# A change to a kernel

A Trainium2 kernel in raw Bass. Each change is traced through the code before it is run; then its result is given, and at the end why.

## The inputs

From the reference program:

~~~python
D_MODEL = 1024
BATCH = 1
SEQ = 1024
DEPTH = 1
DEC_BATCH = 8
DEC_SEQ = 4
PAST_LEN = 8192
PAGE_SIZE = 128
D_A = D_MODEL // 2
H_A = 4
DK = D_A // H_A
DV = D_A // H_A
D_B = D_MODEL - D_A
POOL_WINDOWS = (2, 4, 8, 16)
POOL_GROUP = D_B // len(POOL_WINDOWS)
POOL_HIST = max(POOL_WINDOWS) - 1
D_MIX = D_A + D_B
D_IN = 4 * D_A + D_B
CHUNK = 64
N_EXPERTS = 32
TOP_K = 4
D_FF = 1024
SWIGLU_LIMIT = 7.0
SWIGLU_ALPHA = 1.702
EPS = 1e-6
kernel_name = "hymba_hgrn2_pool_moe_adaln_step"
_drawn_inputs = setup_inputs
def setup_inputs(seed: int = 0) -> dict:
    key = jax.random.key(seed)
    ks = jax.random.split(key, 24)
    f32 = jnp.float32
    nrm = lambda k, shp, s: jax.random.normal(k, shp, f32) * s
    return {
        "x_prompt": nrm(ks[0], (BATCH, SEQ, D_MODEL), 1.0),
        "x_sample": nrm(ks[1], (DEC_BATCH, DEC_SEQ, D_MODEL), 1.0),
        "state_hgrn": nrm(ks[2], (DEPTH, DEC_BATCH, H_A, DK, DV), 0.5),
        "state_pool": nrm(ks[3], (DEPTH, DEC_BATCH, POOL_HIST, D_B), 1.0),
        "c_prompt": nrm(ks[4], (BATCH, D_MODEL), 1.0),
        "c_sample": nrm(ks[5], (DEC_BATCH, D_MODEL), 1.0),
        "w_ada": nrm(ks[6], (DEPTH, D_MODEL, 6 * D_MODEL), 0.5 * D_MODEL ** -0.5),
        "b_ada": nrm(ks[7], (DEPTH, 6 * D_MODEL), 0.02),
        "norm1": 1.0 + nrm(ks[8], (DEPTH, D_MODEL), 0.02),
        "norm2": 1.0 + nrm(ks[9], (DEPTH, D_MODEL), 0.02),
        "w_in": nrm(ks[10], (DEPTH, D_MODEL, D_IN), D_MODEL ** -0.5),
        "lower_bounds": nrm(ks[11], (DEPTH + 1, D_A), 0.5),
        "hgrn_norm": 1.0 + nrm(ks[12], (DEPTH, H_A, DV), 0.02),
        "w_pool": nrm(ks[13], (DEPTH, len(POOL_WINDOWS), POOL_GROUP, POOL_GROUP), POOL_GROUP ** -0.5),
        "pool_scale": 1.0 + nrm(ks[14], (DEPTH, D_B), 0.1),
        "w_out": nrm(ks[15], (DEPTH, D_MIX, D_MODEL), D_MIX ** -0.5),
        "w_router": nrm(ks[16], (DEPTH, D_MODEL, N_EXPERTS), D_MODEL ** -0.5),
        "b_router": nrm(ks[17], (DEPTH, N_EXPERTS), 0.01),
        "w_gu": nrm(ks[18], (DEPTH, N_EXPERTS, D_MODEL, 2 * D_FF), D_MODEL ** -0.5),
        "b_gu": nrm(ks[19], (DEPTH, N_EXPERTS, 2 * D_FF), 0.02),
        "w_down": nrm(ks[20], (DEPTH, N_EXPERTS, D_FF, D_MODEL), D_FF ** -0.5),
        "b_down": nrm(ks[21], (DEPTH, N_EXPERTS, D_MODEL), 0.02),
        "final_norm": 1.0 + nrm(ks[22], (D_MODEL,), 0.02),
    }
def setup_inputs(seed=0):
    import zlib
    import numpy as np
    out = dict(_drawn_inputs(seed))
    spreads = {}
    factors = {'norm1': 3.156,
     'norm2': 3.0,
     'hgrn_norm': 5.531,
     'b_router': 20.056,
     'b_gu': 8.0,
     'b_down': 42.403,
     'final_norm': 7.897}
    for name, (base, spread) in spreads.items():
        noise = np.random.default_rng([zlib.crc32(name.encode()), seed]).standard_normal(out[name].shape)
        drawn = base * np.exp(spread * noise) if base else spread * noise
        out[name] = __import__('jax').numpy.asarray(drawn.astype(out[name].dtype))
    for name, factor in factors.items():
        out[name] = (out[name] * factor).astype(out[name].dtype)
    return out
~~~

## The kernel

This version passes the check below. Parts that the changes do not touch are left out, as marked.

~~~python
from contextlib import ExitStack
import concourse.bass as bass
from concourse import mybir
F32 = mybir.dt.float32
F32R = mybir.dt.float32r
I32 = mybir.dt.int32
U32 = mybir.dt.uint32
ALU = mybir.AluOpType
ACT = mybir.ActivationFunctionType
AX = mybir.AxisListType.X
P = 128
D = 1024
KT = D // P
H = 4
HW = H * P
# ... lines 16 to 28 left out
FF = 1024
FT = FF // P
# ... lines 31 to 33 left out
ITEM = P
TAILS = (32, 64)
TAIL = max(TAILS)
REGION = 12 * ITEM
SLOTS = E * REGION
# ... lines 39 to 41 left out
IDLE = 1 + len(TAILS)
# ... lines 43 to 56 left out
def mixing(nc, a, scratch, out, keep):
    s = Signals(nc, "mix")
    with ExitStack() as ctx:
# ... lines 60 to 97 left out
        S = sb("S", [P, HW])
# ... lines 99 to 119 left out
        im = {n: f[:, j * E:(j + 1) * E] for j, n in enumerate(("m", "t", "cum", "le", "lem", "hot"))}
# ... lines 121 to 141 left out
        T0, T1, L0, L1, X0, X1, X2, X3 = (ctx.enter_context(nc.psum_tensor(n, [P, 512], F32))
# ... lines 143 to 158 left out
        def _(sp):
# ... lines 160 to 189 left out
            def store(t):
# ... lines 191 to 195 left out
                sp.sem_inc(s["met"], 1)
# ... lines 197 to 250 left out
        def _(pe):
# ... lines 252 to 264 left out
            def transpose_h(t, T):
                for half, bank in enumerate((T0, T1)):
# ... lines 267 to 273 left out
            def columns(bank, first, m, T, name):
                if m == 0:
                    pe.wait_ge(s[f"w_in{first // HW}"], 16)
                for kt in range(KT):
                    last = pe.matmul(bank[:, m * T:(m + 1) * T], w_in[:, kt, first + m * P:first + (m + 1) * P],
# ... lines 279 to 281 left out
            def rows(bank, first, T, name):
                pe.wait_ge(s[f"w_in{first // HW}"], 16)
                for kt in range(KT):
                    last = pe.matmul(bank[0:T, :], hT[:, kt * T:(kt + 1) * T], w_in[:, kt, first:first + HW],
                                     start=(kt == 0), stop=(kt == KT - 1))
                last.then_inc(s[name], 1)
            def project_fq(m, T):
                bank, first, name = ((X0, HW, "f_mm"), (X1, 0, "q_mm"))[m // H]
                columns(bank, first, m % H, T, name)
# ... lines 291 to 366 left out
            def project_out(t, T):
# ... lines 368 to 370 left out
                for n, bank in enumerate((X0, X1)):
# ... lines 372 to 379 left out
            def route(t, T):
                for half, bank in enumerate((T0, T1)):
# ... lines 382 to 474 left out
        def _(act):
# ... lines 476 to 481 left out
            def norm(src, T, col, done, tag):
# ... lines 483 to 485 left out
                act.activation(rs[0:T, col:col + 1], ss[0:T, col:col + 1], ACT.Sqrt, scale=1.0 / D, bias=eps[0:T, :]).then_inc(s["root" + tag], 1)
# ... lines 487 to 535 left out
            def norm_o(t, T):
# ... lines 537 to 543 left out
                act.activation(rs[0:T, 2:2 + H], ss[0:T, 2:2 + H], ACT.Sqrt, scale=1.0 / P, bias=eps[0:T, :]).then_inc(s["rooto"], 1)
# ... lines 545 to 547 left out
            def soften(t, T):
                act.wait_ge(s["nmax"], t + 1)
                act.activation(sm[0:T, 1:5], top[0:T, 0:TOPK], ACT.Exp, bias=sm[0:T, 0:1], accum_out=sm[0:T, 5:6]).then_inc(s["etop"], 1)
# ... lines 551 to 645 left out
        def _(dve):
# ... lines 647 to 689 left out
            def levels(t, T, blocks):
                n, base = H * T, t * LV
                def take(i):
# ... lines 693 to 695 left out
                    dve.sem_inc(s["met"], 1)
# ... lines 697 to 700 left out
                for i, B in enumerate(blocks):
# ... lines 702 to 734 left out
            def residual(t, T):
                dve.wait_ge(s["xr_in"], t * 16 + 16)
                dve.wait_ge(s["h2_out"], t * 16 + 16)
                for j, bank in enumerate((X0, X1)):
# ... lines 739 to 757 left out
            def choose(t, T):
                done = t + 1
                dve.wait_ge(s["lg"], done)
                dve.sem_inc(s["met"], 1)
# ... lines 762 to 829 left out
            dve.sem_inc(s["h2_out"], 16)
            dve.sem_inc(s["slotc_free"], 1)
# ... lines 832 to 963 left out
        def _(pool):
# ... lines 965 to 967 left out
            def levels(t, T, blocks):
                n = H * T
                for i, B in enumerate(blocks):
# ... lines 971 to 974 left out
            def keys(t, T):
                pool.wait_ge(s["f"], t + 1)
                pool.sem_inc(s["met"], 1)
# ... lines 978 to 988 left out
            def windows(t, T, nb, src):
# ... lines 990 to 996 left out
                for g, w in enumerate(WINDOWS):
# ... lines 998 to 1005 left out
                    pool.sem_inc(s["met"], 1)
# ... lines 1007 to 1016 left out
            def carry(t):
                pool.wait_ge(s["pool_d"], t + 1)
                pool.sem_inc(s["met"], 1)
# ... lines 1020 to 1023 left out
            def list_slots(t, T):
                pool.wait_ge(s["slotc"], t + 1)
                pool.sem_inc(s["met"], 1)
# ... lines 1027 to 1029 left out
            def listed(t):
                pool.wait_ge(s["listed"], 64 * t + 64)
                pool.sem_inc(s["slotc_free"], 1)
# ... lines 1033 to 1100 left out
            for g, w in enumerate(WINDOWS):
# ... lines 1102 to 1105 left out
            pool.sem_inc(s["carried"], 1)
# ... lines 1107 to 1116 left out
                tile(t, P)
            tile(TILES - 1, NS)
            t, T, n = TILES, NS, H * NS
            levels(t, T, BLOCKS_S)
            decay_q(t, T)
            pool.wait_ge(s["pool_mm"], t)
            windows(t, T, NB, vxs)
            pool.wait_ge(s["g_mm"], t + 1)
            pool.memset(Qz, 0.0).then_inc(s["c0"], 1)
            pool.wait_ge(s["v"], t + 1)
            for j in range(NB):
                last = pool.tensor_scalar(Vz[:, j, :], v[0:NS, :], seqmask[:, j:j + 1], 0.0, ALU.mult, ALU.add)
            last.then_inc(s["Vz"], 1)
            pool.wait_ge(s["c0"], 8)
            pool.wait_ge(s["qb"], t + 1)
            for j in range(NB):
                last = pool.tensor_copy(Qz.rearrange("p (h b t) -> p h b t", h=H, b=NB)[:, :, j, j * TS:(j + 1) * TS],
                                        qb[:, 0:n].rearrange("p (h t) -> p h t", h=H)[:, :, j * TS:(j + 1) * TS])
            last.then_inc(s["Qz"], 1)
            list_slots(t - 1, P)
            listed(t - 1)
            list_slots(t, T)
            pool.wait_ge(s["listed"], 64 * (TILES + 1))
    s.clear()
def experts(nc, a, scratch, keep):
    s = Signals(nc, "moe")
    GU, GRAINS, RING = 2 * KT, 3 * KT, 8
    ORDER = [(kt, b) for kt in range(4) for b in range(2)] + [(kt, b) for b in range(2) for kt in range(4, KT)]
    TAILED = {6: (0, 1, 2), 11: (3, 4, 5, 6, 7)}
    FREED = [max(ORDER.index((kt, 1)), *(q for q, kts in TAILED.items() if kt in kts)) + 1 for kt in range(KT)]
    DN = KT // 2
    with ExitStack() as ctx:
        def sb(name, shape, dt=F32):
            return ctx.enter_context(nc.sbuf_tensor(name, shape, dt))
        def ps(name):
            return ctx.enter_context(nc.psum_tensor(name, [P, 512], F32))
        raw = [sb(f"raw{c}", [P, 2, 1024]) for c in range(KT + DN)]
        hi = [sb(f"hi{j}", [P, 2, 512], F32R) for j in range(RING)]
        lo = [sb(f"lo{j}", [P, 2, 512], F32R) for j in range(RING)]
        table = sb("table", [1, (ITEMS + 2) * 3], I32)
        identm = keep["ident"]
        bgu = sb("bgu", [P, 2 * FF], F32R)
        eye = sb("eye", [P, E])
        sel = sb("sel", [P, P], F32R)
        idx = sb("idx", [P, 3], I32)
        spark = sb("spark", [1, 2])
        nxt = sb("nxt", [P, 3], I32)
        now = sb("now", [P, 3], I32)
        idx_t = sb("idx_t", [P, 3], I32)
        nxt_t = sb("nxt_t", [P, 3], I32)
        idx_u = sb("idx_u", [P, 3], I32)
        nxt_u = sb("nxt_u", [P, 3], I32)
        now_u = sb("now_u", [P, 3], I32)
        now_t = sb("now_t", [P, 3], I32)
        xg_t = sb("xg_t", [TAIL, D])
        xs_t = sb("xs_t", [P, KT * TAIL])
        xg = sb("xg", [P, D])
        xs = sb("xs", [P, KT, 2, P], F32R)
        sig, pair = sb("sigm", [P, 512]), sb("pair", [P, FF])
        gate, up = pair[:, 0:512], pair[:, 512:1024]
        act1 = sb("actm", [P, FF])
        aT = sb("aT", [P, FT, 2, P], F32R)
        y = act1
        act_t = act1[:, 512:1024]
        pg = [[ps(f"pg{u}{b}") for b in range(2)] for u in range(2)]
        py = [ps("py0"), ps("py1")]
        pt = [ps("pt0"), ps("pt1")]
        block = ctx.enter_context(nc.Block())
        gu_view = a["w_gu"][0].rearrange("e (k p) n -> e k p n", p=P)
        dn_view = a["w_down"][0].rearrange("e (k p) n -> e p k n", p=P)
        def field(eng, i, c, top):
            return eng.value_load(table[0:1, bass.ds(i * 3 + c, 1)], min_val=0, max_val=top)
        def rounds(eng, body):
            with eng.Fori(0, ITEMS // BLOCK) as block:
                with eng.If(field(eng, block * BLOCK, 0, IDLE) < IDLE):
                    with eng.Fori(block * (BLOCK // GROUP), block * (BLOCK // GROUP) + BLOCK // GROUP) as group:
                        with eng.If(field(eng, group * GROUP, 0, IDLE) < IDLE):
                            with eng.Fori(group * GROUP, group * GROUP + GROUP) as i:
                                cls = field(eng, i, 0, IDLE)
                                with eng.If(cls < IDLE):
# ... lines 1197 to 1204 stand in the diff
                    with eng.If(cls < 2):
                        body(i, TAILS[0])
                    with eng.Else():
                        body(i, TAILS[1])
            rounds(eng, choose)
        def chunk(q):
            return ORDER[q][0] if q < GU else KT + (q - GU) // 2
        def part(T, u):
            return slice(None) if T == TAILS[0] else u
        def per_group(T):
            return T * FF // P
        def aT_t(T):
            return xs_t[:, 0:KT * T].rearrange("p (c t) -> p c t", t=P)
        def grain(q):
            if q < GU:
                return raw[chunk(q)][:, :, ORDER[q][1] * 512:(ORDER[q][1] + 1) * 512]
            return raw[chunk(q)][:, q % 2, :].rearrange("p (u n) -> p u n", u=2)
        def wait_used(eng, i, q):
            if q < GRAINS - 1:
                eng.wait_ge(s["used"], i * (GRAINS - 1) + q + 1)
            else:
                eng.wait_ge(s["y_mm1"], i + 1)
        @block.sync
        def _(sp):
            sp.dma_start(table[:, :], scratch["table"].rearrange("i c -> (i c)").unsqueeze(0)).then_inc(s["table"], 16)
            for half in range(2):
                sp.dma_start(raw[KT + DN - 1][half * E:(half + 1) * E, :, :].rearrange("e u n -> e (u n)"), a["b_gu"][0]).then_inc(s["b_in"], 16)
            sp.wait_ge(s["table"], 16)
            def load(e, c):
                if c < KT:
                    dst, src = raw[c][:, :, :].rearrange("p u n -> p (u n)"), gu_view[bass.ds(e, 1), c].rearrange("o p n -> (o p) n")
                else:
                    dst, src = raw[c][:, :, :], dn_view[bass.ds(e, 1), :, 2 * (c - KT):2 * (c - KT) + 2, :].rearrange("o p k n -> (o p) k n")
                sp.dma_start(dst, src).then_inc(s[f"raw{c}"], 16)
            e0 = field(sp, 0, 1, E - 1)
            for c in range(KT + DN):
                if c == KT + DN - 1:
                    sp.wait_ge(s["bgu"], 1)
                load(e0, c)
            def reload(i, e_next, c):
                if c < KT:
                    wait_used(sp, i, FREED[c] - 1)
                else:
                    wait_used(sp, i, GU + 2 * (c - KT) + 1)
                load(e_next, c)
            def item(i):
                e_next = field(sp, i + 1, 1, E - 1)
                for c in range(RING // 2):
                    reload(i, e_next, c)
                with sp.If(field(sp, i + 1, 0, IDLE) < IDLE):
                    for c in range(RING // 2, KT + DN):
                        reload(i, e_next, c)
            each_item(sp, item)
        @block.gpsimd
        def _(pool):
            pool.wait_ge(s["table"], 16)
            def load_slots(item):
                first = field(pool, item, 2, SLOTS - ITEM - TAIL)
                pool.dma_start(idx[:, :], scratch["slots"][bass.ds(first, P), :]).then_inc(s["idx"], 16)
                for T, rows in zip(TAILS, (idx_t, idx_u)):
                    for g in range(P // T):
                        pool.dma_start(rows[g * T:(g + 1) * T, :], scratch["slots"][bass.ds(first + P, T), :]).then_inc(s["idx"], 16)
            def gather(item):
                pool.wait_ge(s["idx"], item * 112 + 112)
# ... lines 1269 to 1274 stand in the diff
                pool.wait_ge(s["xg"], item * 16 + 16)
                pool.wait_ge(s["xg_t"], item * 16 + 16)
                pool.sem_inc(s["met"], 1)
                pool.tensor_copy(nxt[:, :], idx[:, :])
                pool.tensor_copy(nxt_t[:, :], idx_t[:, :])
                pool.tensor_copy(nxt_u[:, :], idx_u[:, :]).then_inc(s["nxt"], 1)
                pool.wait_ge(s["nxt"], item + 1)
# ... lines 1282 to 1292 stand in the diff
                pool.tensor_copy(now[:, :], nxt[:, :])
# ... lines 1294 to 1299 stand in the diff
                    pool.sem_inc(s["met"], 1)
                    pool.indirect_dma_start(scratch["acc"][:, :], bass.IndirectOffsetOnAxis(ap=now_u[0:tail, 1:2], axis=0),
                                            pair[0:tail, :], None, compute_op=ALU.add).then_inc(s["y_out"], 16)
                pool.wait_ge(s["y0"], i + 2)
                pool.wait_ge(s["y1"], i + 2)
                pool.sem_inc(s["met"], 1)
                pool.indirect_dma_start(scratch["acc"][:, :], bass.IndirectOffsetOnAxis(ap=now[:, 1:2], axis=0),
                                        y[:, :], None, compute_op=ALU.add).then_inc(s["y_out"], 16 if tail else 32)
                with pool.If(field(pool, i + 1, 0, IDLE) == IDLE):
                    pool.wait_ge(s["y_out"], i * 32 + 64)
                    pool.wait_ge(s["idx"], i * 112 + 336)
                    pool.sem_inc(s["met"], 1)
            per_class(pool, item)
        @block.tensor
        def _(pe):
            def transpose_rows(item, half):
                if half == 0:
                    pe.wait_ge(s["xg"], item * 16 + 16)
                else:
                    pe.wait_ge(s["xlo"], item * 2 + 1)
                for c in range(4):
                    last = pe.transpose(pt[1][:, c * P:(c + 1) * P], xg[:, (half * 4 + c) * P:(half * 4 + c + 1) * P], identm[:, :])
                last.then_inc(s["x_ps"], 1)
            def transpose_act(i, b):
                pe.wait_ge(s["act"], i * 2 + b + 1)
                for c in range(4):
                    last = pe.transpose(pt[0][:, c * P:(c + 1) * P], act1[:, (b * 4 + c) * P:(b * 4 + c + 1) * P], identm[:, :])
                last.then_inc(s["aT_ps"], 1)
            def down_hi(kt, n):
                q = GU + kt
                pe.matmul(py[n][:, :], aT[:, kt, 0, :], hi[q % RING][:, n, :], start=(kt == 0), stop=False)
                pe.matmul(py[n][:, :], aT[:, kt, 0, :], lo[q % RING][:, n, :], start=False, stop=False)
            def down_lo(kt, n):
                return pe.matmul(py[n][:, :], aT[:, kt, 1, :], hi[(GU + kt) % RING][:, n, :], start=False, stop=(kt == KT - 1))
            def tail_rows(i, T):
                pe.wait_ge(s["xg_t"], i * 16 + 16)
                pe.sem_inc(s["met"], 1)
                for kt in range(KT):
                    last = pe.transpose(pt[0][:, kt * T:(kt + 1) * T], xg_t[0:T, kt * P:(kt + 1) * P], identm[0:T, 0:T])
                last.then_inc(s["xt_ps"], 1)
            def tail_bias(T):
                W = per_group(T)
                for u in range(W // 256):
                    for g in range(P // T):
                        pe.matmul(py[u][g * T:(g + 1) * T, :], sel[:, 0:T].bitcast(F32),
                                  bgu[:, :].rearrange("e (u n) -> e u n", u=2)[:, part(T, u), g * W:(g + 1) * W].bitcast(F32), start=True, stop=False)
            def tail_up(kt, T):
                W = per_group(T)
                for u in range(W // 256):
                    for g in range(P // T):
                        last = pe.matmul(py[u][g * T:(g + 1) * T, :], xs_t[:, kt * T:(kt + 1) * T], raw[kt][:, part(T, u), g * W:(g + 1) * W],
                                         start=False, stop=(kt == KT - 1))
                return last
            def tail_act(i, T):
                pe.wait_ge(s["act_t"], i + 1)
                for c in range(per_group(T) // P):
                    last = pe.transpose(pg[0][0][:, c * P:(c + 1) * P], act_t[:, c * P:(c + 1) * P], identm[:, :])
                last.then_inc(s["aTt_ps"], 1)
            def tail_down(kt, T):
                W = per_group(T)
                g, c = kt // (W // P), kt % (W // P)
                for n in range(P // T):
# ... lines 1362 to 1385 stand in the diff
                        pe.wait_ge(s["y1"], i + 1)
                        pe.sem_inc(s["met"], 1)
                        tail_bias(tail)
                    if tail:
                        for k in TAILED.get(q, ()):
# ... lines 1391 to 1402 stand in the diff
                transpose_rows(i + 1, 0)
# ... lines 1404 to 1433 stand in the diff
                        down_hi(kt, n)
                        last = down_lo(kt, n)
                        if n and kt == KT - 2:
                            last.then_inc(s["used"], 1)
                    last.then_inc(s[f"y_mm{n}"], 1)
            pe.wait_ge(s["table"], 16)
# ... lines 1440 to 1446 stand in the diff
                act.wait_ge(s[f"raw{chunk(q % GRAINS)}"], (i + q // GRAINS) * 16 + 16)
                if q >= RING:
                    wait_used(act, i, q - RING)
                act.activation(hi[q % RING][:, :, :], grain(q % GRAINS), ACT.Copy).then_inc(s["hi"], 1)
            def rows_hi(item, half):
                act.wait_ge(s["x_ps"], item * 2 + half + 1)
                act.activation(xs[:, half * 4:half * 4 + 4, 0, :], pt[1][:, :].rearrange("p (k t) -> p k t", k=4), ACT.Copy).then_inc(s["xhi"], 1)
            def squash(i, b):
                act.wait_ge(s["gate"], i * 2 + b + 1)
                act.activation(sig[:, :], gate[:, :], ACT.Sigmoid, scale=ALPHA).then_inc(s["sig"], 1)
            def act_cols(i, b):
                act.wait_ge(s["aT_ps"], i * 2 + b + 1)
                act.activation(aT[:, b * 4:b * 4 + 4, 0, :], pt[0][:, :].rearrange("p (k t) -> p k t", k=4), ACT.Copy).then_inc(s["aT"], 1)
            def item(i, tail):
                act.activation(spark[:, 1:2], spark[:, 0:1], ACT.Sigmoid)
                if tail:
                    act.wait_ge(s["xt_ps"], i + 1)
                    act.activation(xs_t[:, 0:KT * tail], pt[0][:, 0:KT * tail], ACT.Copy).then_inc(s["xt"], 1)
                for q in range(RING, GU + 3):
                    split_hi(i, q)
                if not tail:
                    for name in ("xt", "sig_t", "aT_t", "y_t"):
                        act.sem_inc(s[name], 1)
                if tail:
                    act.wait_ge(s["gate_t"], i + 1)
                    act.activation(sig[:, 0:per_group(tail)], gate[:, 0:per_group(tail)], ACT.Sigmoid, scale=ALPHA).then_inc(s["sig_t"], 1)
                squash(i, 0)
                for q in range(GU + 3, GU + 5):
                    split_hi(i, q)
                act_cols(i, 0)
                if tail:
                    act.wait_ge(s["aTt_ps"], i + 1)
                    act.activation(aT_t(tail), pg[0][0][:, 0:per_group(tail)].rearrange("p (c t) -> p c t", t=P), ACT.Copy).then_inc(s["aT_t"], 1)
                squash(i, 1)
                rows_hi(i + 1, 0)
                split_hi(i, GU + 5)
                split_hi(i, GU + 6)
                act_cols(i, 1)
                rows_hi(i + 1, 1)
                split_hi(i, GU + 7)
                if tail:
                    act.wait_ge(s["yt_mm"], i + 1)
                    T, W = tail, per_group(tail)
                    for n in range(P // T):
                        last = act.activation(pair[0:T, n * W:(n + 1) * W], pg[1][0][n * T:(n + 1) * T, 0:W], ACT.Copy)
                    last.then_inc(s["y_t"], 1)
                for q in range(RING):
                    split_hi(i, GRAINS + q)
                act.wait_ge(s["y_mm0"], i + 1)
                act.wait_ge(s["y_out"], i * 32 + 32)
                act.activation(y[:, 0:512], py[0][:, :], ACT.Copy).then_inc(s["y0"], 1)
                act.wait_ge(s["y_mm1"], i + 1)
                act.activation(y[:, 512:1024], py[1][:, :], ACT.Copy).then_inc(s["y1"], 1)
            act.wait_ge(s["spark"], 1)
            act.sem_inc(s["y0"], 1)
            act.sem_inc(s["y_t"], 1)
            act.wait_ge(s["b_in"], 32)
            act.wait_ge(s["b_zero"], 1)
            act.activation(bgu[:, :], raw[KT + DN - 1][:, :, :].rearrange("e u n -> e (u n)"), ACT.Copy).then_inc(s["bgu_hi"], 1)
            act.wait_ge(s["table"], 16)
            for half in range(2):
                rows_hi(0, half)
            for q in range(RING):
                split_hi(0, q)
            per_class(act, item)
        @block.vector
        def _(dve):
            def split_lo(i, q):
                dve.wait_ge(s["hi"], i * GRAINS + q + 1)
                dve.tensor_tensor(lo[q % RING][:, :, :], grain(q % GRAINS), hi[q % RING][:, :, :].bitcast(F32), ALU.subtract).then_inc(s["lo"], 1)
            def rows_lo(item, half):
                dve.wait_ge(s["xhi"], item * 2 + half + 1)
                dve.tensor_tensor(xs[:, half * 4:half * 4 + 4, 1, :], pt[1][:, :].rearrange("p (k t) -> p k t", k=4),
                                  xs[:, half * 4:half * 4 + 4, 0, :].bitcast(F32), ALU.subtract).then_inc(s["xlo"], 1)
            def swiglu(i, b, tail):
                wait_used(dve, i, (GU - 4 if b == 0 else GU) - 1)
                if b:
                    dve.wait_ge(s["act"], i * 2 + 1)
                else:
                    dve.wait_ge(s["act_t"], i + 1)
                    dve.wait_ge(s["y_out"], i * 32 + 32)
                dve.tensor_scalar(gate[:, :], pg[0][b][:, :], LIMIT, None, ALU.min).then_inc(s["gate"], 1)
                dve.tensor_scalar(up[:, :], pg[1][b][:, :], -LIMIT, LIMIT, ALU.max, ALU.min).then_inc(s["up"], 1)
# ... lines 1530 to 1534 left out
                dve.wait_ge(s["up"], i * 2 + b + 3)
                if tail and b:
                    dve.wait_ge(s["aTt_ps"], i + 1)
                dve.scalar_tensor_tensor(out=act1[:, b * 512:(b + 1) * 512], in0=up[:, :], scalar=1.0, in1=gate[:, :],
                                         op0=ALU.add, op1=ALU.mult).then_inc(s["act"], 1)
            def swiglu_tail(i, T):
# ... lines 1541 to 1544 left out
                dve.wait_ge(s["gt_mm"], i + 1)
                dve.wait_ge(s["y_out"], i * 32 + 32)
                dve.tensor_scalar(gate[:, 0:W], gate_ps, LIMIT, None, ALU.min).then_inc(s["gate_t"], 1)
                dve.tensor_scalar(up[:, 0:W], up_ps, -LIMIT, LIMIT, ALU.max, ALU.min).then_inc(s["up_t"], 1)
# ... lines 1549 to 1554 left out
                dve.scalar_tensor_tensor(out=act_t[:, 0:W], in0=up[:, 0:W], scalar=1.0, in1=gate[:, 0:W],
                                         op0=ALU.add, op1=ALU.mult).then_inc(s["act_t"], 1)
            def act_lo(i, b):
                dve.wait_ge(s["aT"], i * 2 + b + 1)
                dve.tensor_tensor(aT[:, b * 4:b * 4 + 4, 1, :], pt[0][:, :].rearrange("p (k t) -> p k t", k=4),
                                  aT[:, b * 4:b * 4 + 4, 0, :].bitcast(F32), ALU.subtract).then_inc(s["alo"], 1)
            def select(item):
                e = field(dve, item, 1, E - 1)
                dve.tensor_copy(sel[:, :].unsqueeze(1), eye[:, bass.ds(e, 1)].unsqueeze(2).broadcast_to([P, 1, P])).then_inc(s["sel"], 1)
            def item(i, tail):
                for q in range(RING, GU + 3):
                    split_lo(i, q)
                if tail:
                    swiglu_tail(i, tail)
                else:
                    for name in ("gate_t", "up_t", "glu_t", "act_t"):
                        dve.sem_inc(s[name], 1)
                swiglu(i, 0, tail)
                for q in range(GU + 3, GU + 5):
                    split_lo(i, q)
                act_lo(i, 0)
                swiglu(i, 1, tail)
                rows_lo(i + 1, 0)
                split_lo(i, GU + 5)
                split_lo(i, GU + 6)
# ... lines 1580 to 1582 left out
                split_lo(i, GU + 7)
                for q in range(RING):
                    split_lo(i, GRAINS + q)
            dve.memset(spark[:, 0:1], 0.0).then_inc(s["spark"], 1)
            dve.sem_inc(s["y1"], 1)
            dve.sem_inc(s["up"], 2)
            dve.memset(raw[KT + DN - 1][2 * E:P, :, :], 0.0).then_inc(s["b_zero"], 1)
# ... lines 1590 to 1595 left out
            dve.tensor_tensor(bgu[E:2 * E, :], raw[KT + DN - 1][E:2 * E, :, :].rearrange("e u n -> e (u n)"), bgu[E:2 * E, :].bitcast(F32), ALU.subtract).then_inc(s["bgu"], 1)
# ... lines 1597 to 1600 left out
            for q in range(RING):
                split_lo(0, q)
            per_class(dve, item)
    s.clear()
def combination(nc, a, scratch, out, keep):
    s = Signals(nc, "cmb")
    with ExitStack() as ctx:
# ... lines 1608 to 1631 left out
        def _(pe):
# ... lines 1633 to 1637 left out
            for t, T in tiles:
# ... lines 1639 to 1643 left out
                last.then_inc(s["bias"], 1)
        @block.scalar
        def _(act):
# ... lines 1647 to 1656 left out
            for t, T in tiles:
# ... lines 1658 to 1660 left out
                act.activation(r[0:T, t:t + 1], ss[0:T, t:t + 1], ACT.Sqrt, scale=1.0 / D, bias=eps[0:T, :]).then_inc(s["root"], 1)
# ... lines 1662 to 1670 left out
        def _(dve):
            def gather(t, T):
                dve.wait_ge(s["bias"], t + 1)
# ... lines 1674 to 1737 left out
~~~

## The check

Each version is built for the chip and then run in the instruction-level simulator with its race detector on. The run must end, and the outputs must be finite and agree with the reference within bounds. A version can fail by a data race, a semaphore race, a deadlock, NaN or inf, wrong values, a read of memory that it has not written, or a refusal by the build. The simulator fills memory that was never written with NaN and refuses most reads of bytes that still belong to an earlier tile. The race detector takes semaphore waits and drains, with what follows from them, as order. Queue order serves between TensorE's matmuls and transposes, except in the row-tile case below; on another engine it does not order a compute instruction's write after an earlier compute instruction's read, whatever the distance. It also counts as data races, when nothing orders them, two engines on one PSUM bank and 32-partition quadrant, reads included; two matmuls from different row tiles of one tiling mode into one bank and quadrant; and two Pool instructions in which different Q7 cores both read or both write the same 16 partitions, the cores being counted from each operand's start partition. A wait on an engine's compute instruction covers its earlier compute instructions. Most reads of SBUF or PSUM bytes last written under another tensor's name are refused, padding included.

## Change 1, to the kernel above

~~~diff
--- before.py
+++ after.py
@@ -1197,8 +1197,14 @@
                                     body(i, cls)
         def each_item(eng, body):
             rounds(eng, lambda i, cls: body(i))
-        def per_class(eng, body):
+        def per_class(eng, body, head=None, foot=None):
             def choose(i, cls):
+                if head:
+                    head(i)
+                split(i, cls)
+                if foot:
+                    foot(i)
+            def split(i, cls):
                 with eng.If(cls < 1):
                     body(i, 0)
                 with eng.Else():
@@ -1269,6 +1275,7 @@
                 pool.sem_inc(s["met"], 1)
                 pool.indirect_dma_start(xg[:, :], None, scratch["h2"][:, :],
                                         bass.IndirectOffsetOnAxis(ap=idx[:, 0:1], axis=0)).then_inc(s["xg"], 16)
+            def gather_tail():
                 pool.indirect_dma_start(xg_t[:, :], None, scratch["h2"][:, :],
                                         bass.IndirectOffsetOnAxis(ap=idx_u[0:TAIL, 0:1], axis=0)).then_inc(s["xg_t"], 16)
             def rotate(item):
@@ -1282,11 +1289,11 @@
                 load_slots(item + 1)
             load_slots(0)
             gather(0)
+            gather_tail()
             pool.dma_start(now[:, :], scratch["slots"][0:P, :]).then_inc(s["y_out"], 32)
             rotate(0)
             def item(i, tail):
                 pool.wait_ge(s["x_ps"], i * 2 + 2)
-                pool.wait_ge(s["xt_ps"], i + 1)
                 gather(i + 1)
                 pool.wait_ge(s["y_out"], i * 32 + 32)
                 pool.sem_inc(s["met"], 1)
@@ -1294,6 +1301,9 @@
                 pool.tensor_copy(now_t[:, :], nxt_t[:, :])
                 pool.tensor_copy(now_u[:, :], nxt_u[:, :]).then_inc(s["now"], 1)
                 pool.wait_ge(s["now"], i + 1)
+                pool.wait_ge(s["xt_ps"], i + 1)
+                pool.sem_inc(s["met"], 1)
+                gather_tail()
                 rotate(i + 1)
                 if tail:
                     pool.wait_ge(s["y_t"], i + 2)
@@ -1362,24 +1372,52 @@
                     last = pe.matmul(pg[1][0][n * T:(n + 1) * T, 0:W], aT_t(T)[:, c, g * T:(g + 1) * T],
                                      raw[KT + kt // 2][:, kt % 2, n * W:(n + 1) * W], start=(kt == 0), stop=(kt == KT - 1))
                 return last
+            def down_tail(i, first, T):
+                for c in range(2):
+                    pe.wait_ge(s[f"raw{KT + first // 2 + c}"], i * 16 + 16)
+                for k in range(4):
+                    last = tail_down(first + k, T)
+                return last
+            HEAD, FOOT = 4, 4
+            def bias(i, b):
+                if b == 0:
+                    pe.wait_ge(s["sel"], i + 1)
+                    pe.wait_ge(s["xlo"], i * 2 + 2)
+                    pe.wait_ge(s["y_t"], i + 1)
+                pe.wait_ge(s["up"], i * 2 + 1 + b)
+                for u in range(2):
+                    pe.matmul(pg[u][b][:, :], sel[:, :], bgu[:, u * FF + b * 512:u * FF + (b + 1) * 512], start=True, stop=False)
+            def up_grain(i, q):
+                kt, b = ORDER[q]
+                pe.wait_ge(s["lo"], i * GRAINS + q + 1)
+                wh, wl = hi[q % RING], lo[q % RING]
+                for u in range(2):
+                    pe.matmul(pg[u][b][:, :], xs[:, kt, 0, :], wh[:, u, :], start=False, stop=False)
+                    pe.matmul(pg[u][b][:, :], xs[:, kt, 0, :], wl[:, u, :], start=False, stop=False)
+                for u in range(2):
+                    last = pe.matmul(pg[u][b][:, :], xs[:, kt, 1, :], wh[:, u, :], start=False, stop=(kt == KT - 1))
+                last.then_inc(s["used"], 1)
+            def down_grain(i, kt):
+                pe.wait_ge(s["lo"], i * GRAINS + GU + kt + 1)
+                for n in range(2):
+                    down_hi(kt, n)
+                if kt % 4 == 0:
+                    pe.wait_ge(s["alo"], i * 2 + kt // 4 + 1)
+                for n in range(2):
+                    last = down_lo(kt, n)
+                last.then_inc(s["used"], 1)
+            def head(i):
+                for q in range(HEAD):
+                    if q < 2:
+                        bias(i, q)
+                    up_grain(i, q)
             def item(i, tail):
                 if tail:
                     tail_rows(i, tail)
-                for q, (kt, b) in enumerate(ORDER):
-                    if kt == 0:
-                        if b == 0:
-                            pe.wait_ge(s["sel"], i + 1)
-                            pe.wait_ge(s["xlo"], i * 2 + 2)
-                        pe.wait_ge(s["up"], i * 2 + 1 + b)
-                        if b == 0:
-                            pe.wait_ge(s["y_t"], i + 1)
-                            if not tail:
-                                for name in ("xt_ps", "gt_mm", "aTt_ps", "yt_mm"):
-                                    pe.sem_inc(s[name], 1)
-                        for u in range(2):
-                            pe.matmul(pg[u][b][:, :], sel[:, :], bgu[:, u * FF + b * 512:u * FF + (b + 1) * 512], start=True, stop=False)
-                    pe.wait_ge(s["lo"], i * GRAINS + q + 1)
-                    wh, wl = hi[q % RING], lo[q % RING]
+                else:
+                    for name in ("xt_ps", "gt_mm", "aTt_ps", "yt_mm"):
+                        pe.sem_inc(s[name], 1)
+                for q in range(HEAD, GU):
                     if tail and q == min(TAILED):
                         pe.wait_ge(s["xt"], i + 1)
                         pe.wait_ge(s["y0"], i + 1)
@@ -1391,12 +1429,7 @@
                             last = tail_up(k, tail)
                         if q == GU - 5:
                             last.then_inc(s["gt_mm"], 1)
-                    for u in range(2):
-                        pe.matmul(pg[u][b][:, :], xs[:, kt, 0, :], wh[:, u, :], start=False, stop=False)
-                        pe.matmul(pg[u][b][:, :], xs[:, kt, 0, :], wl[:, u, :], start=False, stop=False)
-                    for u in range(2):
-                        last = pe.matmul(pg[u][b][:, :], xs[:, kt, 1, :], wh[:, u, :], start=False, stop=(kt == KT - 1))
-                    last.then_inc(s["used"], 1)
+                    up_grain(i, q)
                 transpose_act(i, 0)
                 if tail:
                     tail_act(i, tail)
@@ -1404,30 +1437,21 @@
                 pe.wait_ge(s["aT"], i * 2 + 1)
                 pe.wait_ge(s["y0"], i + 1)
                 pe.wait_ge(s["y1"], i + 1)
-                for kt in range(KT - 2):
+                for kt in range(FOOT):
                     if kt == 2:
                         transpose_act(i, 1)
                     if kt == 3:
                         transpose_rows(i + 1, 1)
-                    if kt == 4:
-                        pe.wait_ge(s["aT"], i * 2 + 2)
-                    if tail and kt % 4 == 0:
-                        if kt == 0:
-                            pe.wait_ge(s["aT_t"], i + 1)
-                        for c in range(2):
-                            pe.wait_ge(s[f"raw{KT + kt // 2 + c}"], i * 16 + 16)
-                        for k in range(4):
-                            last = tail_down(kt + k, tail)
-                        if kt:
-                            last.then_inc(s["yt_mm"], 1)
-                    pe.wait_ge(s["lo"], i * GRAINS + GU + kt + 1)
-                    for n in range(2):
-                        down_hi(kt, n)
-                    if kt % 4 == 0:
-                        pe.wait_ge(s["alo"], i * 2 + kt // 4 + 1)
-                    for n in range(2):
-                        last = down_lo(kt, n)
-                    last.then_inc(s["used"], 1)
+                    if tail and kt == 0:
+                        pe.wait_ge(s["aT_t"], i + 1)
+                        down_tail(i, 0, tail)
+                    down_grain(i, kt)
+                pe.wait_ge(s["aT"], i * 2 + 2)
+                if tail:
+                    down_tail(i, FOOT, tail).then_inc(s["yt_mm"], 1)
+            def foot(i):
+                for kt in range(FOOT, KT - 2):
+                    down_grain(i, kt)
                 pe.wait_ge(s["lo"], i * GRAINS + GRAINS)
                 for n in range(2):
                     for kt in (KT - 2, KT - 1):
@@ -1440,7 +1464,7 @@
             for half in range(2):
                 transpose_rows(0, half)
             pe.wait_ge(s["bgu"], 1)
-            per_class(pe, item)
+            per_class(pe, item, head, foot)
         @block.scalar
         def _(act):
             def split_hi(i, q):
~~~

### Trace

1. Hunks in order.
   - `per_class` gains `head` and `foot`, issued outside `If(cls < 1)`; `split` holds the old branching.
   - `gather` loses its second DMA, which becomes `gather_tail` (writes `xg_t`, reads `idx_u`, increments `xg_t`).
   - The prologue calls both. In Pool's `item` the `xt_ps` wait moves below the `now` wait, followed by `gather_tail()`.
   - PE gets `down_tail`, `bias`, `up_grain`, `down_grain`, `head` (grains 0 to 3) and `foot` (down grains 4 and 5 and the ending). `tail_rows` and the four `sem_inc` move behind `head`. The loop runs over `range(HEAD, GU)`, and the `lo` wait now sits inside `up_grain`.
   - The down loop is cut at `FOOT` = 4, with the `aT` wait to 2i+2 after it.
   - PE passes `head, foot`; ACT and DVE pass neither.

2. Pool, trip i. Does `gather(i + 1)` overwrite `xg` too early? It follows `x_ps >= i * 2 + 2`, which covers both transposed halves of item i. Next come `y_out >= 32i+32`, the three copies and `now >= i+1`. Then `xt_ps >= i+1` stands before `gather_tail()`. The only reader of `xg_t` is `tail_rows(i)`, whose last transpose increments `xt_ps`, so the overwrite is ordered after the read. `idx_u` was loaded in `rotate(i)` and awaited through `idx` inside `gather(i + 1)`. It is not reloaded until `rotate(i + 1)` has waited `xg_t >= (i+1)*16+16`. Trip 0 uses the prologue pair, where `gather(0)` waits `idx >= 112` first. All of these accesses are ordered.

3. Can the later `xt_ps` wait close a cycle? At trip i Pool needs `tail_rows(i)`, which needs `xg_t >= 16i+16`, issued in trip i-1 or the prologue. PE now reaches it after `head(i)`, which waits on:
   - `sel` to i+1 and `xlo` to 2i+2, with `rows_lo(i, 1)` belonging to DVE's item i-1 (its exact line is left out);
   - `y_t` to i+1, from ACT's item i-1;
   - `up` to 2i+1 and 2i+2;
   - `lo` for grains 0 to 3, made by `for q in range(RING): split_lo(i, GRAINS + q)` at the end of item i-1 or in the prologue.

   None of these needs ACT's item i, which for a tail begins with `xt_ps >= i+1`. PE therefore gets through `head` and raises it. No cycle appears.

4. Do the biases in `head` overwrite live PSUM? For b=0, `pg[1][0]` was last read by DVE in item i-1. After the initial 2, that read makes `up` 2i+1, exactly the value awaited. ACT's tail reads of `pg[0][0]` and `pg[1][0]` precede its `y_t` increment, awaited at i+1. For b=1, `up` = 2i+2 covers `pg[1][1]` and the earlier DVE read of `pg[0][1]`. Both banks of each pair are free.

5. Could a sequencer increment overtake an engine increment on `xt_ps`, `gt_mm`, `aTt_ps` or `yt_mm`? Suppose item i-1 has a tail and item i has none. The `sem_inc` follows `head(i)`, which waited `y_t >= i+1`. ACT raised that after `yt_mm >= i`, the last of the four on PE. The counts stay ordered.

6. `tail_rows(i)` writes `pt[0]`. Its last readers are `act_cols(i-1, 1)` and `act_lo(i-1, 1)`. `down_grain(i-1, 4)` in `foot` waits `alo >= 2i`, and `alo` follows `aT`. That suffices.

7. Down half. `down_tail(i, 0)` waits `raw8` and `raw9` and covers kt 0 to 3. `down_tail(i, 4)` waits `raw10` and `raw11` and covers kt 4 to 7. Those are the old indices. `aT >= 2i+2` is waited on in both branches before `foot` reads `aT[:, 4, 0, :]`. The `used` increments keep their count: 16 up grains plus 6 down grains plus the one at KT-2, which is 23 = `GRAINS - 1`. SP's reload of `raw10` awaits the kt=5 grain, behind all `tail_down` calls. This part holds.

8. The up loop has a changed order inside each trip. The old trip ran `pe.wait_ge(s["lo"], i * GRAINS + q + 1)`, then the tail work, then the grain's matmuls. The new trip runs the tail work first, and `up_grain(i, q)` waits for `lo` only afterwards. Did the tail work depend on that wait? `tail_up` reads `raw[kt][:, part(T, u), ...]`, DMA-written bytes, and contains no wait. The printed lines around it are `if tail:`, `for k in TAILED.get(q, ()):`, `last = tail_up(k, tail)`. The line numbers are consecutive (1389, 1390, 1391), so no `raw` wait hides there.

9. The order by hand:

   | q | grain (kt, b) |
   |---|---|
   | 0, 1 | (0,0), (0,1) |
   | 2, 3 | (1,0), (1,1) |
   | 4, 5 | (2,0), (2,1) |
   | 6, 7 | (3,0), (3,1) |
   | 8, 9, 10, 11 | (4,0), (5,0), (6,0), (7,0) |
   | 12 to 15 | (4,1) to (7,1) |

   At q=6 the tail reads `raw[0]`, `raw[1]` and `raw[2]`. PE has waited `lo` for grains 0 to 5. Each of these follows `hi`, which ACT made after `raw{chunk}`, so chunks 0 to 2 have landed. The lost wait on grain 6 costs nothing here.

10. At q=11 the tail reads `raw[3]` to `raw[7]`. The latest `lo` wait before it is grain 10's, `24i + 11`. That proves chunks 3, 4, 5 and 6. Chunk 7 first appears in grain 11, where ACT's `split_hi(i, 11)` waits `raw7 >= 16i+16` before `hi` reaches `24i + 12`. PE waits for `24i + 12` only inside `up_grain(i, 11)`, after `tail_up(7, tail)` has been issued.

11. Does another chain carry the `raw7` completion to PE? Item i's other waits before q=11 are `sel`, `xlo`, `y_t`, `up`, `xg_t`, `xt`, `y0` and `y1`. Those come from ACT or DVE work before grain 11: the splits at the end of item i-1 touch only grains 0 to 7, that is chunks 0 to 3. SP's load of `raw[7]` for item i was issued in item i-1 after `used`, and SP never waits for its completion. `lo` at `24i + 11` comes from DVE's grain 10, which waited only for `hi` grain 10. Completion of `raw6` says nothing of `raw7` either: `raw7` is a later load with its own semaphore, and "DMA: Bandwidth & Descriptors" in the Trainium skill says that only the full semaphore count means the data has landed. The read of `raw[7]` is unordered with the DMA write.

12. Is the path taken? It needs an item of class 1 or 2. With 1056 tokens times 4 choices over 32 experts, the mean is 132 rows against a 128-row item, so tail items are expected. In item 0 the initial load is unordered in the same way. In later items the reload is the racing write.

13. Weighing. Steps 2 to 7 found order for the moved gather, the biases and the increments. Step 10 leaves one pair open: SP's DMA write of `raw[7]` and PE's `tail_up(7, ...)` read. A detector that takes waits as order has nothing between them on any schedule with a tail item. Stale or never-written bytes (wrong values, or a refused read) are possible only if timing is bad, so they rank below. The forecast is a data race on `raw[7]`.

Verdict before the run: it fails with a data race (chance of passing: 4 in 100).

### Result

The version failed with a data race.

~~~text
RaceCondition: Single-core race (core 0)
READ(raw7) without proper synchronization with prior op WRITE(raw7) that updates moe_raw7 to 32, but this READ only waited on moe_raw7 >= 16 since its last clear or decrement (12 increments before that are not counted). The prior op is SDMA packets on HWDGE queue of SP (qSPDynamicHW) engines 0,1,2,3,4,5,6,7,8,9,10,11,12,13,14,15 (#150 on engine 0).
Prior Instruction I-3924 :  SP DMACopy out=[dt.float32@raw7_set:[[2048, 128], [1, 2048]], R64[SP_bcreg0_lo:SP_bcreg0_hi]] in=[dt.float32@in_w_gu_set:R[SP_tmp_3922][[2048, 128], [1, 2048]], R64[SP_bcreg0_lo:SP_bcreg0_hi]] queue=qSPDynamicHW mode=Copy oob_is_err=True cce_op=AluOpType.bypass single_packet=False ant_dge_precooked=True  update:S[moe_raw7]+=16
Current Instruction I-4926 :  PE Matmult out=[dt.float32@py0_set:[[512, 32], [1, 512]]] in=[dt.float32@raw7_set:[[2048, 128], [1024, 2], [1, 256]], dt.float32@xs_t_set+224:[[512, 128], [1, 32]]] start_tensor_calc=False stop_tensor_calc=True tile_size=(128, 32) tile_position=(0, 0) 
~~~

## Trying a fix

Step 10 found this fault: PE's Matmult I-4926 into py0 is `tail_up(7, tail)` reading `raw7`, SP's reload I-3924 raises moe_raw7 to 32, and only 16 was waited for. Grain q's `lo` wait must again precede the tail reads; `up_grain` alone places it too late.

~~~diff
--- before.py
+++ after.py
@@ -1426,4 +1426,5 @@
                         tail_bias(tail)
                     if tail:
+                        pe.wait_ge(s["lo"], i * GRAINS + q + 1)
                         for k in TAILED.get(q, ()):
                             last = tail_up(k, tail)
~~~

At q=11 PE now waits for `lo` 24i + 12, which follows `hi` 24i + 12 and hence ACT's `raw7` wait for 16i+16, so the read follows the reload. Grain 6 is covered likewise. DVE makes these splits before `swiglu_tail` waits for `gt_mm`, and grain 11's ring slot needs only grain 3 of `head`, so no cycle is expected. The second wait in `up_grain` changes no count. A fault hidden behind the first remains the main risk. Chance of passing: 88 in 100.

The patched version passed the check.

The run confirms that waiting for `lo` before the tail reads cures the race; the patched version was not run on a chip. At q=11 it gives up issuing `tail_up` for chunks 3 to 6 ahead of grain 11's split. At q=6 the wait is not needed for chunks 0 to 2. A wait for `raw7` at 16i+16 before `tail_up(7, tail)`, in the manner of `down_tail`, would be another place.

## Why change 1 failed

The message gives the rule: a read of `raw7` needs a wait that implies that load's full count. `tail_up` holds none, so in the passing kernel grain q's `lo` wait, standing before the tail work, protected it. A chip is exposed too: by the Trainium skill's DMA page only the full count shows landed data, so PE could multiply the previous expert's weights.

The trace in hindsight. The forecast of a data race on `raw7` was right. Steps 8 to 11 decided it: the moved wait, the order table, the two `lo` counts, and the search for another chain.

One sentence of step 11 is false in part. It says that the listed waits come from ACT or DVE work, but `xg_t` is raised by Pool's gather DMA. That gather waits for nothing that follows item i's load of `raw7`, so the step's conclusion holds. Step 4 calls DVE the last reader of `pg[1][0]` in item i-1. After a tail item the last reader is ACT, whose reads the same step orders through `y_t`, so its conclusion holds too.

Step 12 inferred tail items from an average; the 32-wide `xs_t` operand in the message settles that. The same step called item 0 unordered too. The code supports this if item 0 has a tail, but the message shows only the load that reaches 32.

Step 3 rested in part on DVE's left-out lines that call `rows_lo(i, 1)` and `select(i)`. The patched version passed with the moved gather and the new `head` and `foot`, so the closures of steps 2 to 7 met no objection in the simulator.

To carry over. When a wait is moved later, into a helper or elsewhere, list every read and write that stood between its old place and its new one. For each, check that what still stands before it orders it after the accesses that it must follow. For a read of bytes that a DMA from SP writes, as here, that means a wait which implies that the same load's data has landed, such as one that implies its full count.
